# A change to a kernel

A Trainium2 kernel in raw Bass. Each change is traced through the code before it is run; then its result is given, and at the end why.

## The inputs

From the reference program:

~~~python
D_MODEL = 1024
BATCH = 1
SEQ = 256
DEPTH = 2
D_BRANCH = 512
M_HEADS = 4
M_HEAD_DIM = D_BRANCH // M_HEADS
M_CHUNK = 64
M_CONV = 4
R_BLOCKS = 8
R_BLOCK_DIM = D_BRANCH // R_BLOCKS
R_CONV = 4
R_C = 8.0
A_HEADS = 8
A_HEAD_DIM = D_BRANCH // A_HEADS
IDX_HEADS = 8
IDX_DIM = 64
TOPK_MAX = 256
Q_BLOCK = 128
ROPE_THETA = 10000.0
D_FF = 3 * D_MODEL
FFN_CONV = 3
EPS = 1e-6
IN_SPLITS = (
    2 * D_BRANCH,
    D_BRANCH,
    D_BRANCH,
    M_HEADS,
    M_HEADS,
    D_BRANCH,
    D_BRANCH,
    D_BRANCH,
    D_BRANCH,
    D_BRANCH,
    IDX_HEADS * IDX_DIM,
    IDX_DIM,
    IDX_HEADS,
    3 * D_MODEL,
)
N_IN = sum(IN_SPLITS)
DEPTH_2 = 1
D_MIX = 2 * D_MODEL
D_SSD = D_MIX // 2
D_SC = D_MIX - D_SSD
SSD_HEADDIM = 64
SSD_HEADS = D_SSD // SSD_HEADDIM
SSD_GROUPS = 4
SSD_HPG = SSD_HEADS // SSD_GROUPS
SSD_STATE = 128
SSD_CONV = 4
D_XBC = D_SSD + 2 * SSD_GROUPS * SSD_STATE
CHUNK = 128
SC_GROUPS = 16
SC_CONV = 3
N_META = 16
META_PAD = CHUNK - N_META
def setup_inputs(seed=0):
    out = dict(first_inputs(seed))
    for name, value in second_inputs(seed + 1).items():
        if name != "x":
            out[name + "_2"] = value
    return out
def setup_inputs(seed=0):
    import zlib
    import numpy as np
    out = dict(_drawn_inputs(seed))
    spreads = {}
    factors = {'mlstm_i_bias': 64.0,
     'rglru_b_a': 7.557,
     'rglru_b_x': 3.866,
     'ssd_norm_2': 10.044,
     'sc_norm_2': 11.072,
     'router_group_b_2': 24.818,
     'router_expert_b_2': 39.574,
     'norm_final_2': 8.067,
     'mlstm_conv_b': 2.917,
     'mlstm_norm': 2.784,
     'ssd_conv_b_2': 3.128,
     'norm_ffn_2': 7.451}
    for name, (base, spread) in spreads.items():
        noise = np.random.default_rng([zlib.crc32(name.encode()), seed]).standard_normal(out[name].shape)
        drawn = base * np.exp(spread * noise) if base else spread * noise
        out[name] = __import__('jax').numpy.asarray(drawn.astype(out[name].dtype))
    for name, factor in factors.items():
        out[name] = (out[name] * factor).astype(out[name].dtype)
    return out
~~~

## The kernel

This version passes the check below. Parts that the changes do not touch are left out, as marked.

~~~python
import math
from contextlib import ExitStack
import numpy as np
import concourse.bass as bass
from concourse import mybir
F32 = mybir.dt.float32
F32R = mybir.dt.float32r
I32 = mybir.dt.int32
ALU = mybir.AluOpType
ACT = mybir.ActivationFunctionType
AX_X = mybir.AxisListType.X
P = 128
T = 256
D = 1024
KT = D // P
DEPTH = 2
DB = 512
NB = DB // P
# ... lines 19 to 21 left out
HEADS_A = 8
# ... lines 23 to 27 left out
M_NORM, M_CW, M_CB, M_G, M_RW, M_RB, M_BA, M_BX, M_LAM, M_IB, M_FB, M_N = (
    0, 8, 40, 48, 52, 68, 72, 76, 80, 84, 85, 86)
F_CW, F_CB, F_NORM, F_N = 0, 72, 96, 104
# ... lines 31 to 84 left out
Q_NFIN, Q_NMIX, Q_CW, Q_CB, Q_D, Q_G, Q_SW, Q_SG, Q_NFF, Q_NOUT, Q_DT, Q_AL, Q_RB, Q_N = (
# ... lines 86 to 106 left out
COUNT = dict(
    hi_ready=PER_LAYER, lo_ready0=PER_LAYER // RING, lo_ready1=PER_LAYER // RING, lo_ready2=PER_LAYER // RING,
    group_done=G_LAYER, evac_act=EV_ACT, evac_dve=EV_DVE,
    landed0=16 * PER_LAYER // RING, landed1=16 * PER_LAYER // RING, landed2=16 * PER_LAYER // RING,
    par_w=64, small_landed=64, small_hi=1, small_lo=1, small_done=1,
    squares=8, squares_added=2, sum_done=2, std_ready=2, scaled=8, act_hi=4, act_lo=4, x_ready=8,
    u_hi=4, u_lo=4, ff_scaled=N_FF, ff_up=N_FF,
    conv_tap=6, silu_done=4,
    lam_abs=1, lam_exp=1, lam_ready=1, lru_gates=2, lru_i=1, lru_in=1, lru_a=1, lru_ratio=1, lru_root=1,
# ... lines 116 to 122 stand in the diff
)
def program(nc, xT, positions, par_1, consts, w_in, w_a, w_x, w_branch, w_out, ffn_up, ffn_down,
            par_2, mask_2, metaT, w_in_2, w_out_2, w_group, w_expert, e_gate, e_up, e_down, out):
    ctx = ExitStack()
    with ctx:
        first, second, mid, moe = ExitStack(), ExitStack(), ExitStack(), ExitStack()
        def sb(name, shape, dt=F32, scope=ctx):
            return scope.enter_context(nc.sbuf_tensor(name, shape, dt))
        psum = [ctx.enter_context(nc.psum_tensor(f"bank{i}", [P, 512], F32)) for i in range(8)]
        main = psum[0:2]
        sem = {n: ctx.enter_context(nc.semaphore(n)) for n in COUNT}
# ... lines 134 to 149 left out
        act_h = sb("act_h", [P, KT, T], F32R, first)
        act_l = sb("act_l", [P, KT, T], F32R, first)
# ... lines 152 to 154 left out
        pm = [par_all[:, l, 0:M_N] for l in range(DEPTH)]
        pf = [par_all[:, l, M_N:M_N + F_N] for l in range(DEPTH)]
        wa = sb("wa", [P, NB, P], scope=first)
        wx = sb("wx", [P, NB, P], scope=first)
        lam8 = sb("lam8", [P, 2, NB], scope=first)
        y_h = [sb(f"y_h{i}", [P, NB, T], F32R, first) for i in range(2)]
        y_l = [sb(f"y_l{i}", [P, NB, T], F32R, first) for i in range(2)]
        work = sb("work", [P, 62 * T], scope=first)
# ... lines 163 to 171 left out
        p2 = second.enter_context(nc.sbuf_tensor("p2", [P, Q_N], F32, side="right"))
        w_route = second.enter_context(nc.sbuf_tensor("w_route", [P, KT, 20], F32, side="right"))
        nff_m = second.enter_context(nc.sbuf_tensor("nff_m", [P, KT], F32, side="right"))
# ... lines 175 to 208 left out
        def at(kb, *shape):
            n = int(np.prod(shape))
            tile, kb = (work_b, kb - 57) if 57 <= kb < 73 else (work, kb - 16 if kb >= 73 else kb)
            o = int(kb * T)
            ap = tile[:, o:o + n]
            if len(shape) == 1:
                return ap
            names = "abcd"[:len(shape)]
            return ap.rearrange(f"p ({' '.join(names)}) -> p {' '.join(names)}",
                                **{a: s for a, s in zip(names[1:], shape[1:])})
        ident = cst[:, K_ID:K_ID + P]
        rot = cst[:, K_ROT:K_ROT + P]
        norm_f = at(0, KT, T)
        qi = at(0, NB, T)
        rope_in = [at(4, 2, T), at(6, 2, T)]
        prob = at(0, HEADS_A, T)
        q_c, k_c = at(8, NB, T), at(12, NB, T)
        v_c = at(16, 2, DB)
        ki = at(20, T)
# ... lines 228 to 234 stand in the diff
        mqk = at(49, 2 * NB, T)
        mv = at(57, 2, DB)
        mo = at(61, NB, T)
        e_m, w_m = at(65, 384), at(66.5, 384)
        em_b, den_b, h_m, c_m, s_m, std_m = (at(68 + i, T) for i in range(6))
        gate = at(74, NB, T)
        small_raw = at(74, KT, P)
        small_h = y_h[1][:].rearrange("p b t -> p (b t)").rearrange("p (k m) -> p k m", k=KT)
        small_l = y_l[1][:].rearrange("p b t -> p (b t)").rearrange("p (k m) -> p k m", k=KT)
        u_sq, u_std, u_r = at(16, KT, T), at(24, T), at(25, T)
        ff_in = at(33, 2, T)
        sums_std, sums_r = at(65, T), at(66, T)
        f_row, t0, t1, t2, t3, g_row = (work[0:4, (50 + i) * T:(51 + i) * T] for i in range(6))
        rope_ki, f_in, ki_sin = at(49, T), at(50, T), at(51, T)
        iw = tiny[0:12, 0:T]
        m_row, em_r = tiny[0:4, T:2 * T], tiny[0:4, 2 * T:3 * T]
        lt = [tiny[:, 768 + 4 * i:772 + 4 * i] for i in range(5)]
        aw = tiny[:, 800:824].rearrange("p (s j) -> p s j", s=2)
        top8, a_max, a_sum, a_neg = (tiny[:, 824 + 8 * i:832 + 8 * i] for i in range(4))
        spare, spare_act = tiny[:, 856:857], tiny[:, 857:858]
        hid_f, ff_c, ff_g = at(0, 2, T), at(2, 2, T), at(4, 2, T)
        hid_h, hid_l = y_h[0], y_l[0]
        merge_t = [at(8, 2, T), at(10, 2, T)]
        y_attn = at(45, NB, T)
# ... lines 259 to 333 left out
        def need(eng, name, L, k):
            v = L * COUNT[name] + k
            if not isinstance(v, int) or v > 0:
                eng.wait_ge(sem[name], v)
        class Own:
# ... lines 339 to 343 left out
            def settle(self):
                self.eng.wait_ge(self.sem, self.base + self.k)
# ... lines 346 to 352 left out
        def lower_done(eng, L, c, n=0):
# ... lines 354 to 356 left out
        def slot_free(eng, L, c, n=0):
# ... lines 358 to 528 left out
        def _(pool):
# ... lines 530 to 559 left out
            nc.gpsimd.tensor_tensor(w_route[:], w_route[:], p2[:, Q_NFF:Q_NFF + KT].unsqueeze(2)
                                    .to_broadcast([P, KT, 20]), ALU.mult).then_inc(sem["moe_consts"], 1)
# ... lines 562 to 571 left out
        def _(act):
            own = Own(act, "own_act")
            A = nc.scalar.activation
            def split(L, c, n=0):
                need(act, landed(c), L, 16 * n + 16 * (c // RING + 1))
                slot_free(act, L, c, n)
                nc.scalar.copy(w_hi[c % RING][:], w_raw[c % RING][:]).then_inc(sem["hi_ready"], 1)
            def raw_upper(L, i):
                need(act, "x_ready", L, i + 1)
                for k in (2 * i, 2 * i + 1):
                    ins = A(u_h[:, k, :], x_t[:, k, :], ACT.Copy, scale=pf[L][:, F_NORM + k:F_NORM + k + 1])
                ins.then_inc(sem["u_hi"], 1)
            def raw_square(L, i):
                A(u_sq[:, 2 * i:2 * i + 2, :], x_t[:, 2 * i:2 * i + 2, :], ACT.Square).then_inc(sem["squares"], 1)
            def raw_deviation(L):
                own(A(spare_act, eps[:], ACT.Sqrt))
                need(act, "sum_done", L, 2)
                A(u_std, psum[7][:, 0:T], ACT.Sqrt, bias=eps[:], scale=1.0 / D).then_inc(sem["std_ready"], 1)
            def norm(L):
                own(A(spare_act, eps[:], ACT.Sqrt))
                for i in range(4):
                    need(act, "x_ready", L, 0)
                    A(norm_f[:, 2 * i:2 * i + 2, :], x_t[:, 2 * i:2 * i + 2, :], ACT.Square)\
                        .then_inc(sem["squares"], 1)
                need(act, "sum_done", L, 1)
                A(sums_std, psum[7][:, 0:T], ACT.Sqrt, bias=eps[:], scale=1.0 / D).then_inc(sem["std_ready"], 1)
                for i in range(4):
                    need(act, "scaled", L, 2 * i + 2)
                    nc.scalar.copy(act_h[:, 2 * i:2 * i + 2, :], norm_f[:, 2 * i:2 * i + 2, :])\
                        .then_inc(sem["act_hi"], 1)
            def evacuate(L, c):
# ... lines 603 to 608 left out
                if kind in ("rx", "mqk"):
                    dst, w, b, n = (lru_x, M_RW + 3 * 4, M_RB, 0) if kind == "rx" else (mqk, M_CW + 3 * 8, M_CB, 2)
                    for h in range(2):
                        j = 2 * i + h
                        ins = A(dst[:, j, :], ps[:, h, :], ACT.Identity, bias=pm[L][:, b + j:b + j + 1],
                                scale=pm[L][:, w + j:w + j + 1])
# ... lines 615 to 621 left out
                elif kind in ("qi", "q", "k"):
# ... lines 623 to 626 left out
                    ins = nc.scalar.copy(rope_in[n % 2], ps)
                elif kind == "v":
                    ins = nc.scalar.copy(v_c[:, :, i * 256:i * 256 + 256], ps)
                elif kind == "mv":
                    ins = nc.scalar.copy(mv[:, :, i * 256:i * 256 + 256], ps)
                elif kind == "mo":
                    ins = A(mo[:, 2 * i:2 * i + 2, :], ps, ACT.Sigmoid)
                elif kind == "gate":
# ... lines 635 to 638 left out
                    ins = A(gate[:, b:b + 2, :], ps, ACT.Tanh, scale=0.5)
                ins.then_inc(sem["evac_act"], 1)
            def silu(L, i):
                need(act, "evac_dve", L, 2 + i + 1)
                A(mqk[:, 2 * i:2 * i + 2, :], mqk[:, 2 * i:2 * i + 2, :], ACT.Silu).then_inc(sem["silu_done"], 1)
            def before(L):
# ... lines 645 to 647 left out
                nc.scalar.copy(small_h, small_raw).then_inc(sem["small_hi"], 1)
                need(act, "lam_abs", L, 1)
                A(lt[1], lt[0], ACT.Exp, scale=-1.0).then_inc(sem["lam_exp"], 1)
            def attention_exp(L, tile, heads):
                width = T if tile == 0 else P
                need(act, "max_ready", L, tile + 1)
                for h in heads:
                    pr = prob[:, h, 0:width]
                    ins = A(pr, pr, ACT.Exp, bias=a_neg[:, h:h + 1], accum_out=a_sum[:, h:h + 1])
                    if h < HEADS_A - 1:
# ... lines 658 to 663 stand in the diff
                s, half = (i // 2, i % 2) if i < 4 else (0, i % 2)
                nc.scalar.copy(prob_t[:, s, 4 * half:4 * half + 4, :],
                               ps[:].rearrange("p (h t) -> p h t", h=4)).then_inc(sem["turned"], 1)
            def mlstm(L, part, h):
                if part == ML_EXP:
                    need(act, "ml_sub", L, h + 1)
                    A(e_m, e_m, ACT.Exp, scale=-1.0).then_inc(sem["ml_exp"], 1)
                    if h >= 1:
                        need(act, "ml_h", L, h)
                    nc.scalar.copy(em_b, psum[6][:, 256:512]).then_inc(sem["ml_emb"], 1)
                if part == ML_SQUARE:
                    need(act, "ml_cent", L, h + 1)
                    A(s_m, c_m, ACT.Square).then_inc(sem["ml_sq"], 1)
                if part == ML_STD:
                    need(act, "ml_var", L, h + 1)
                    if h:
                        need(act, "y_lo", L, 1 + h)
                    A(std_m, psum[5][:, 256:512], ACT.Sqrt, bias=eps[:], scale=1.0 / P).then_inc(sem["ml_std"], 1)
                if part == ML_SPLIT:
                    y_upper(L, 2 + h, y_h[1][:, h, :], std_m)
            def y_upper(L, k, dst, src):
# ... lines 685 to 690 stand in the diff
                    turned(L, i + 1)
                for part, h in mlstm_parts(c, (ML_EXP, ML_SQUARE, ML_STD, ML_SPLIT)):
# ... lines 693 to 704 stand in the diff
                            bank = psum[(4, 2)[gate_i] + b // 2][:, 256 * (b % 2):256 * (b % 2) + 256]
                            ins = A(dst[:, b, :], bank, ACT.Sigmoid, bias=pm[L][:, bias + b:bias + b + 1])
                            if gate_i == 1 and b == NB - 1:
# ... lines 708 to 740 stand in the diff
                        if i >= 2:
# ... lines 742 to 749 stand in the diff
                if c in (MERGE - 1, MERGE):
                    for i in ((0, 1) if c < MERGE else (2, 3)):
                        need(act, "wb_sum", L, 4 + i + 1)
                        nc.scalar.mul(act_h[:, 2 * i:2 * i + 2, :], merged[:, 2 * i:2 * i + 2, :], 0.5)\
                            .then_inc(sem["merged_hi"], 1)
            def ffn_gate(L, n):
                need(act, "ff_scaled", L, n + 1)
                for h in range(2):
                    j = 2 * n + h
                    ins = A(ff_c[:, h, :], ff_in[:, h, :], ACT.Identity,
                            bias=pf[L][:, bass.ds(F_CB + j, 1)], scale=pf[L][:, bass.ds(F_CW + 48 + j, 1)])
# ... lines 761 to 767 left out
            def ffn_hidden(L, n):
# ... lines 769 to 771 left out
                nc.scalar.copy(hid_h[:, 0:2, :], hid_f).then_inc(sem["ff_hi"], 1)
# ... lines 773 to 814 left out
            def split_2(c):
                need(act, landed(c), DEPTH, 16 * (c // RING + 1))
                slot_free_2(act, c)
                nc.scalar.copy(w_hi[c % RING][:], w_raw[c % RING][:]).then_inc(sem["hi_ready"], 1)
            def deviation(n, out, width, bank=psum[7]):
                need(act, "sum_done", DEPTH, n + 1)
                A(out, bank[:, 0:width], ACT.Sqrt, bias=eps[:], scale=1.0 / D).then_inc(sem["std_ready"], 1)
            def upper_2(n, width):
                for i in range(4):
                    need(act, "scaled", DEPTH, 8 * n + 2 * i + 2)
                    nc.scalar.copy(act2_h[:, 2 * i:2 * i + 2, 0:width], norm_f2[:, 2 * i:2 * i + 2, 0:width])\
                        .then_inc(sem["act_hi"], 1)
            def evacuate_2(c):
                kind, i = SECTION_2[c]
                for half in range(2):
# ... lines 830 to 835 left out
                    if kind in ("x", "B", "C"):
                        dst, k = {"x": (xs, j), "B": (b_s, 8 + j), "C": (c_s, 12 + j)}[kind]
                        A(dst[:, j, :], ps[:, 0:TM], ACT.Identity, bias=p2[:, Q_CB + k:Q_CB + k + 1],
                          scale=p2[:, Q_CW + 48 + k:Q_CW + 49 + k]).then_inc(sem["tap_2"], 1)
                    elif kind == "z":
                        A(zs[:, j, :], ps[:, 0:T], ACT.Silu).then_inc(sem["ev_act_2"], 1)
                    else:
                        if j == 0:
                            act.wait_ge(sem["cb_ready"], 8)
                        nc.scalar.copy(ch[:, j, :], ps[:, 0:TM]).then_inc(sem["ev_act_2"], 1)
# ... lines 846 to 850 left out
            def ahead_2(c):
                if 11 <= c <= 18:
                    for h in (2 * (c - 11), 2 * (c - 11) + 1):
                        act.wait_ge(sem["decay_sub"], h + 1)
                        A(decay[h % 2], decay[h % 2], ACT.Exp).then_inc(sem["decay_exp"], 1)
                for g in at_step(SSD_STEPS, c, 2):
                    act.wait_ge(sem["ssd_norm"], g + 1)
                    nc.scalar.copy(y2_h[:, 2 * g:2 * g + 2, :], zs[:, 2 * g:2 * g + 2, :]).then_inc(sem["y2_hi"], 1)
                for g in at_step(SSD_STEPS, c, 0):
                    act.wait_ge(sem["ssd_gated"], g + 1)
                    A(gsq, gy, ACT.Square).then_inc(sem["ssd_sq"], 1)
# ... lines 862 to 869 left out
                for i in at_step(SC_STEPS, c, 1):
                    act.wait_ge(sem["sc_sum"], i + 1)
                    A(sc_s[i % 2], psum[4 + i % 2][:].rearrange("p (b t) -> p b t", b=2), ACT.Sqrt, bias=eps[:],
                      scale=1.0 / 64).then_inc(sem["sc_std"], 1)
                for i in at_step(SC_STEPS, c, 0):
                    act.wait_ge(sem["ev_dve_2"], evacuations_2(20 + i + 1, True))
                    A(sc_s[i % 2], v_sc[:, 2 * i:2 * i + 2, :], ACT.Square).then_inc(sem["sc_sq"], 1)
            def side_2(c):
                if c == 1:
# ... lines 879 to 881 left out
                    A(a_col[0:HEADS_S, :], p2[0:HEADS_S, Q_AL:Q_AL + 1], ACT.Exp).then_inc(sem["a_exp"], 1)
                    act.wait_ge(sem["dt_abs"], 1)
                    A(rows2[2], rows2[1], ACT.Exp, scale=-1.0).then_inc(sem["dt_exp"], 1)
                if c == 2:
# ... lines 886 to 888 left out
                    nc.scalar.copy(rows_h[:], decay_row[:, META:TM]).then_inc(sem["rows_hi"], 1)
# ... lines 890 to 905 left out
            def moe_upper(i):
                moe_land_done(act, i)
                moe_slot_free(act, i)
                nc.scalar.copy(hi_m[i % SPLITS], raw_m[i % RAWS]).then_inc(sem["hi_ready"], 1)
# ... lines 910 to 914 left out
            def moe_hidden(e):
                need(act, "turn_done", DEPTH, TURNED_MOE + e + 1)
                nc.scalar.copy(hidden[e][0], psum[2][:].rearrange("p (f t) -> p f t", f=4)).then_inc(sem["ff_hi"], 1)
            def moe_out(q):
                if q:
                    need(act, "bank_done", DEPTH, 4 * q)
                for b in range(2):
# ... lines 922 to 925 left out
                    nc.scalar.copy(o_h[:, b * 512:b * 512 + 512], psum[3 + b][:]).then_inc(sem["merged_hi"], 1)
# ... lines 927 to 954 left out
            A(token_std, psum[0][:, 40:42], ACT.Sqrt, bias=eps[:], scale=1.0 / D).then_inc(sem["route_act"], 1)
            act.wait_ge(sem["route_dve"], ROUTE_SCALE)
            for n, (half, s) in enumerate(((0, 0), (0, 1), (1, 0), (1, 1))):
                need(act, "turn_done", DEPTH, n + 1)
                A(ut_h[:, s, half * 512:half * 512 + 512], psum[4 + n][:], ACT.Copy, scale=token_r[:, s:s + 1])\
                    .then_inc(sem["turned"], 1)
            act.wait_ge(sem["route_dve"], ROUTE_MAX)
            A(route[0], route[0], ACT.Exp).then_inc(sem["route_act"], 1)
# ... lines 963 to 969 left out
            A(rcol[4], rcol[4], ACT.Exp).then_inc(sem["route_act"], 1)
            for k in range(KT):
                A(xt_h[:, k, 4 * P:SLOTS], psum[4 + k // 4][:, (k % 4) * P:(k % 4) * P + P], ACT.Copy,
                  scale=nff_m[:, k:k + 1]).then_inc(sem["act_hi"], 1)
            for i, (kind, e, half) in enumerate(MOE):
# ... lines 975 to 978 left out
                if (kind, e, half) == ("U", 0, 1):
                    for n in range(3):
# ... lines 981 to 983 left out
                        nc.scalar.copy(slots_t[:, q:q + w, :], psum[(5, 7, 5)[n]][:, 0:w * T]
                                       .rearrange("p (q t) -> p q t", q=w)).then_inc(sem["turned"], 1)
# ... lines 986 to 997 left out
        def _(dve):
# ... lines 999 to 1001 left out
            def step(ins):
                own(ins)
                own.settle()
# ... lines 1005 to 1083 left out
            def before(L):
# ... lines 1085 to 1087 left out
                V.tensor_tensor(small_l, small_raw, small_h.bitcast(F32), ALU.subtract).then_inc(sem["small_lo"], 1)
                lam = pm[L][:, M_LAM:M_LAM + NB]
# ... lines 1090 to 1094 left out
                own(V.tensor_scalar(lam8[:, 0, :], lt[0], 8.0, None, ALU.mult))
                own.settle()
                V.tensor_scalar(lam8[:, 1, :], lt[0], -8.0, None, ALU.mult).then_inc(sem["lam_ready"], 1)
            def rope(L, i):
                dst = (qi, q_c, k_c)[i // 2][:, 2 * (i % 2):2 * (i % 2) + 2, :]
                need(dve, f"rope_swap{i % 2}", L, 64 * (i // 2 + 1))
                own(V.tensor_tensor(rope_sin[i % 2], rope_sin[i % 2],
                                    sin_t[:].unsqueeze(1).to_broadcast([P, 2, T]), ALU.mult))
                own.settle()
                need(dve, "rope_cos", L, i + 1)
                V.tensor_tensor(dst, dst, rope_sin[i % 2], ALU.add).then_inc(sem["rope_done"], 1)
            def rope_key(L):
# ... lines 1107 to 1109 left out
                own(V.tensor_tensor(ki[up, :], rope_ki[up, :], cos_t[up, :], ALU.mult))
                own.settle()
                step(V.tensor_tensor(ki[up, :], ki[up, :], ki_sin[up, :], ALU.add))
                V.tensor_copy(ki[0:64, :], ki[up, :]).then_inc(sem["rope_done"], 1)
            def gate_rows(L, part):
                if part == 0:
                    need(dve, "rows_ready", L, 1)
                    step(V.tensor_copy(f_row, f_in[32:36, :]))
                    STT(t0, f_row, -1.0, f_row, ALU.mult, ALU.max).then_inc(sem["f_abs"], 1)
                    step(V.tensor_scalar(f_row, f_row, 0.0, None, ALU.min))
                if part == 1:
                    need(dve, "f_exp", L, 1)
                    log1p_half(t1, t0, t2, t3)
                if part == 2:
                    step(STT(t0, t2, -2.0, f_row, ALU.mult, ALU.add))
                    step(V.tensor_tensor_scan(g_row, ones[0:4, :], t0, 0.0, ALU.mult, ALU.add))
                    V.tensor_tensor(iw[0:4, :], iw[0:4, :], g_row, ALU.subtract).then_inc(sem["a_row"], 1)
                    need(dve, "a_row", L, 1)
                    step(V.tensor_tensor_scan(m_row, iw[0:4, :], iw[0:4, :], 0.0, ALU.max, ALU.max))
                    V.tensor_tensor(em_r, g_row, m_row, ALU.add).then_inc(sem["m_row"], 1)
                if part == 3:
                    need(dve, "aw_turned", L, 1)
                    ps = psum[5][:, 256:280].rearrange("p (s j) -> p s j", s=2)
                    own(V.tensor_copy(aw[:, :, 0:4], ps[:, :, 0:4]))
                    V.tensor_scalar(aw[:, :, 4:12], ps[:, :, 4:12], 8.0 ** -0.5 * 64.0 ** -0.5, None, ALU.mult)\
                        .then_inc(sem["aw_ready"], 1)
            def index_unit(L, u):
# ... lines 1137 to 1139 left out
                width = T if tile else P
                vis = cst[:, K_VIS:K_VIS + T] if tile else cst[:, K_VIS + P:K_VIS + T]
                for i in (2 * u, 2 * u + 1):
                    need(dve, "idx_relu", L, i + 1)
                    heads = 2 if tile else 4
                    r = relu[i % 2].rearrange("p b t -> p (b t)").rearrange("p (h s) -> p h s", h=heads)
                    for j in range(heads):
                        h = (4 * u if tile else 0) + i % 2 + 2 * j
                        first = h == 0
                        ins = STT(score[:, 0:width], r[:, j, :], aw[:, tile, 4 + h:5 + h],
                                  vis if first else score[:, 0:width], ALU.mult, ALU.add)
# ... lines 1151 to 1155 left out
            def select(L, tile, part):
                width = T if tile else P
                a, b = score[:, 0:width], score_work[:, 0:width]
# ... lines 1159 to 1168 left out
                STT(mask[tile][:, 0:width], b, BIG, vis, ALU.mult, ALU.add).then_inc(sem["mask_ready"], 1)
            def logits(L, u):
                tile = 1 if u < 2 else 0
                need(dve, "mask_ready", L, 1 if tile else 2)
                for i in range(2):
                    need(dve, "att_done", L, 2 * u + i + 1)
                    if u == 2 and i == 0:
                        need(dve, "turned", L, 4)
                    if tile:
                        ps = psum[(4 if u == 1 else 2) + i][:].rearrange("p (h s) -> p h s", h=2)
                        dst = prob[:, 4 * u + i:4 * u + 4:2, :]
                        m = mask[1].unsqueeze(1).to_broadcast([P, 2, T])
                    else:
                        ps = psum[2 + i][:].rearrange("p (h s) -> p h s", h=4)
                        dst = prob[:, i:HEADS_A:2, 0:P]
# ... lines 1184 to 1200 stand in the diff
                ins = V.tensor_copy(y_attn[:, :, tile * P:tile * P + P],
                                    psum[2][:].rearrange("p (b t) -> p b t", b=NB))
                ins.then_inc(sem["pv_out" if n == 0 else "yc_ready"], 1)
            def mlstm(L, part, h):
                if part == ML_ROWS:
                    need(dve, "ml_rows", L, h + 1)
                    mk = cst[:, K_CAUS:K_CAUS + T]
                    if h:
# ... lines 1209 to 1218 left out
                if part == ML_NUM:
# ... lines 1220 to 1223 left out
                    step(V.reciprocal(den_b, den_b))
# ... lines 1225 to 1231 left out
                    STT(c_m, psum[5][:, 0:256], -1.0 / P, h_m, ALU.mult, ALU.add).then_inc(sem["ml_cent"], 1)
                if part == ML_STD:
                    need(dve, "ml_std", L, h + 1)
                    step(V.reciprocal(s_m, std_m))
                    step(STT(c_m, c_m, pm[L][:, M_G + h:M_G + h + 1], s_m, ALU.mult, ALU.mult))
                    V.tensor_tensor(std_m, c_m, mo[:, h, :], ALU.mult).then_inc(sem["y_ready"], 1)
                if part == ML_SPLIT:
                    need(dve, "y_hi", L, 2 + h)
# ... lines 1240 to 1246 stand in the diff
                if c in (16, 22):
                    normalise(L, (c - 16) // 6)
                for part, h in mlstm_parts(c, (ML_EXP, ML_STD, ML_SPLIT)):
# ... lines 1250 to 1270 stand in the diff
                    step(V.tensor_tensor(lru_i, lru_i, lru_t, ALU.mult))
                    for b in range(NB):
                        own(V.tensor_tensor_scan(lru_x[:, b, :], lru_r[:, b, :], lru_i[:, b, :], 0.0,
                                                 ALU.mult, ALU.add))
                    own.settle()
                    V.tensor_tensor(lru_x, lru_x, lru_g, ALU.mult).then_inc(sem["y_ready"], 1)
                if c == 8:
                    rope(L, 3)
                    gate_rows(L, 3)
# ... lines 1280 to 1294 left out
                if c == 19:
                    pv_out(L, 0)
# ... lines 1297 to 1299 left out
                if c == 24:
                    pv_out(L, 1)
                for part, h in mlstm_parts(c, (ML_ROWS, ML_NUM, ML_MEAN)):
                    mlstm(L, part, h)
                if c == 26:
                    need(dve, "yc_hi", L, 1)
                    V.tensor_tensor(y_l[0][:], y_attn, y_h[0][:].bitcast(F32), ALU.subtract)\
                        .then_inc(sem["yc_lo"], 1)
                if c in (MERGE - 1, MERGE):
                    for i in ((0, 1) if c < MERGE else (2, 3)):
                        need(dve, "merged_hi", L, i + 1)
                        STT(act_l[:, 2 * i:2 * i + 2, :], merged[:, 2 * i:2 * i + 2, :], 0.5,
                            act_h[:, 2 * i:2 * i + 2, :].bitcast(F32), ALU.mult, ALU.subtract)\
                            .then_inc(sem["merged_lo"], 1)
            def of_tokens(count):
                return u_r.unsqueeze(1).to_broadcast([P, count, T])
            def ffn_conv(L, n):
# ... lines 1317 to 1320 left out
                for s in (1, 2):
# ... lines 1322 to 1329 left out
                    if s == 1:
                        own.settle()
# ... lines 1332 to 1618 left out
            def route_groups():
# ... lines 1620 to 1625 left out
                V.reciprocal(token_r, token_std).then_inc(sem["route_dve"], 1)
# ... lines 1627 to 1793 left out
        def _(pe):
            mm = nc.tensor.matmul
            def product(out, a_hi, a_lo, b_hi, b_lo, first, last):
                mm(out, a_hi, b_hi, start=first, stop=False, skip_group_check=True)
                mm(out, a_hi, b_lo, start=False, stop=False, skip_group_check=True)
                return mm(out, a_lo, b_hi, start=False, stop=last, skip_group_check=True)
# ... lines 1800 to 1809 left out
            def chunk(L, c):
# ... lines 1811 to 1833 left out
                for m in range(2):
                    for k in range(KT):
# ... lines 1836 to 1844 left out
                        else:
                            cs = slice(m * P, m * P + P)
                            ins = product(o, whi[:, k, cs], wlo[:, k, cs], act_h[:, k, :], act_l[:, k, :],
# ... lines 1848 to 1855 left out
            def mlstm(L, part, h):
                if part == ML_ROWS:
                    if h == 0:
                        need(pe, "em_row", L, 1)
# ... lines 1860 to 1864 left out
                    pick = ident[0:4, h:h + 1].to_broadcast([4, P])
                    mm(psum[6][:, 0:T], pick, m_row, start=True, stop=True)
                    mm(psum[6][:, T:2 * T], pick, em_r, start=True, stop=True)
# ... lines 1868 to 1889 left out
            def attention_scores(L, u):
                tile = 1 if u < 2 else 0
                for i in range(2):
                    heads = range(4 * u + i, 4 * u + 4, 2) if tile else range(i, HEADS_A, 2)
                    width = T if tile else P
# ... lines 1895 to 1897 left out
                    if u == 2:
                        need(pe, "turned", L, 4)
                        need(pe, "pv_out", L, 1)
                    for j, h in enumerate(heads):
                        r = slice(64 * (h % 2), 64 * (h % 2) + 64)
                        ins = mm(psum[(4 if u == 1 else 2) + i][:, j * width:j * width + width],
                                 q_c[r, h // 2, tile * P:tile * P + P], k_c[r, h // 2, 0:width],
                                 start=True, stop=True)
                    ins.then_inc(sem["att_done"], 1)
            def index_scores(L, u):
                tile = 1 if u < 2 else 0
                for i in range(2):
# ... lines 1910 to 1915 left out
                    width = T if tile else P
                    heads = range(4 * u + i, 4 * u + 4, 2) if tile else range(i, HEADS_A, 2)
                    for j, h in enumerate(heads):
                        r = slice(64 * (h % 2), 64 * (h % 2) + 64)
                        ins = mm(psum[2 + i][:, j * width:j * width + width],
                                 qi[r, h // 2, tile * P:tile * P + P], ki[r, 0:width], start=True, stop=True)
                    ins.then_inc(sem["idx_done"], 1)
            def turn_probs(L, i):
                s, half = (i // 2, i % 2) if i < 4 else (0, i % 2)
                need(pe, "prob_ready", L, 1 if i < 4 else 2)
                if i in (2, 3):
                    need(pe, "turned", L, i - 1)
                for j in range(4):
                    ins = nc.tensor.transpose(psum[2 + i % 2][:, j * P:j * P + P],
                                              prob[:, 4 * half + j, s * P:s * P + P], ident)
                ins.then_inc(sem["turn_done"], 1)
            def values(L, n):
                need(pe, "turned", L, 4 if n == 0 else 6)
                if n == 1:
                    need(pe, "pv_out", L, 1)
                spans = (0, 1) if n == 0 else (0,)
                for h in range(HEADS_A):
                    for s in spans:
                        r = 64 * (h % 2)
                        ins = mm(psum[2][r:r + 64, (h // 2) * P:(h // 2) * P + P],
                                 v_c[:, s, h * 64:h * 64 + 64], prob_t[:, s, h, :],
                                 start=s == spans[0], stop=s == spans[-1], skip_group_check=True)
# ... lines 1943 to 1948 stand in the diff
                        for b in range(NB):
# ... lines 1950 to 1960 stand in the diff
                    for s in range(2):
                        ins = nc.tensor.transpose(psum[5][:, 256 + 12 * s:268 + 12 * s], iw[:, s * P:s * P + P],
                                                  ident[0:12, 0:12])
                    ins.then_inc(sem["aw_turned"], 1)
                if c in (8, 9, 10):
                    index_scores(L, c - 8)
                if c in (12, 13):
# ... lines 1968 to 1980 left out
            def ffn_up_part(L, n, part):
# ... lines 1982 to 1992 left out
                for m, k in pairs_first if by_pair else rows_first:
# ... lines 1994 to 1996 left out
                    ins = product(main[part][:, m * T:m * T + T], whi[:, k, cs], wlo[:, k, cs],
                                  u_h[:, k, :], u_l[:, k, :], m == 0 and k == 0, k == KT - 1)
                ins.then_inc(sem["group_done"], 1)
            def ffn_down_part(L, n, first, last):
# ... lines 2001 to 2005 left out
                for m in range(KT):
                    for k in range(2):
                        cs = slice(m * P, m * P + P)
                        ins = product(psum[2 + m // 2][:, (m % 2) * T:(m % 2) * T + T], whi[:, k, cs], wlo[:, k, cs],
# ... lines 2010 to 2034 left out
            def sum_squares(n, width):
                need(pe, "squares_added", DEPTH, n + 1)
                mm(psum[7][:, 0:width], ones[:, 0:P], norm_f2[:, 0, 0:width], start=True, stop=True)\
# ... lines 2038 to 2150 left out
            def route_logits(i):
                pe.wait_ge(sem["x2_ready"], i + 1)
                for s in range(2):
# ... lines 2154 to 2157 left out
                    if i % 2:
                        ins.then_inc(sem["turn_done"], 1)
# ... lines 2160 to 2197 left out
            def slot_tables():
# ... lines 2199 to 2204 left out
                for n in range(3):
# ... lines 2206 to 2214 left out
                    ins.then_inc(sem["turn_done"], 1)
# ... lines 2216 to 2232 left out
            def moe_turn(e):
# ... lines 2234 to 2242 left out
                ins.then_inc(sem["turn_done"], 1)
# ... lines 2244 to 2387 left out
~~~

## The check

Each version is built for the chip and then run in the instruction-level simulator with its race detector on. The run must end, and the outputs must be finite and agree with the reference within bounds. A version can fail by a data race, a semaphore race, a deadlock, NaN or inf, wrong values, a read of memory that it has not written, or a refusal by the build. The simulator fills memory that was never written with NaN and refuses most reads of bytes that still belong to an earlier tile.

## Change 1, to the kernel above

~~~diff
--- before.py
+++ after.py
@@ -116,7 +116,7 @@
     y_ready=5, yc_ready=1, y_hi=5, y_lo=5, yc_hi=1, yc_lo=1,
     rows_ready=1, f_abs=1, f_exp=1, a_row=1, m_row=1, em_row=1, aw_turned=1, aw_ready=1,
     rope_cos=6, rope_swap0=192, rope_swap1=192, ki_swap=32, rope_done=7, idx_done=6, idx_relu=6, idx_used=6, mask_ready=2,
-    att_done=6, logits_ready=6, max_ready=2, prob_exp=2, prob_ready=2, turn_done=6, turned=6, pv_done=2, pv_out=1,
+    att_done=6, logits_ready=6, max_ready=2, prob_exp=2, prob_sum=2, prob_ready=2, turn_done=6, turned=6, pv_done=2, pv_out=1,
     ml_rows=4, ml_sub=4, ml_exp=4, ml_weight=4, ml_num=4, ml_h=4, ml_mean=4, ml_cent=4, ml_sq=4, ml_var=4,
     ml_std=4, ml_emb=4, wb_sum=8, merged_hi=4, merged_lo=4,
     ff_tap=N_FF, ff_conv=N_FF, ff_gelu=N_FF, ff_prod=N_FF, ff_hi=N_FF, ff_lo=N_FF, bank_done=3,
@@ -228,7 +228,7 @@
         score, score_work = at(21, T), at(22, T)
         mask = [at(23.5, P), at(24, T)]
         rope_sin = [at(25, 2, T), at(27, 2, T)]
-        relu = [at(37, 2, T), at(39, 2, T)]
+        relu = [at(57, 2, T), at(59, 2, T)]
         lru_x, lru_g, lru_r, lru_i, lru_t = (at(29 + 4 * i, NB, T) for i in range(5))
         prob_t = at(29, 2, HEADS_A, P)
         merged = at(37, KT, T)
@@ -658,6 +658,14 @@
                         own(ins)
                     else:
                         ins.then_inc(sem["prob_exp"], 1)
+            def normalise(L, n):
+                need(act, "prob_sum", L, n + 1)
+                for h in range(HEADS_A):
+                    pr = prob[:, h, 0:(T, P)[n]]
+                    ins = A(pr, pr, ACT.Copy, scale=a_max[:, h:h + 1])
+                    if h < HEADS_A - 1:
+                        own(ins)
+                ins.then_inc(sem["prob_ready"], 1)
             def turned(L, i):
                 need(act, "turn_done", L, i + 1)
                 ps = psum[2 + i % 2]
@@ -685,6 +693,8 @@
                 need(act, "y_ready", L, k)
                 nc.scalar.copy(dst, src).then_inc(sem["y_hi"], 1)
             def ahead(L, c):
+                if c in (17, 23):
+                    normalise(L, (c - 17) // 6)
                 if c in (18, 19, 24):
                     i = {18: 0, 19: 2, 24: 4}[c]
                     turned(L, i)
@@ -693,12 +703,20 @@
                     mlstm(L, part, h)
             def side(L, c):
                 if c == 14:
+                    need(act, "m_row", L, 1)
+                    A(em_r, em_r, ACT.Exp, scale=-1.0).then_inc(sem["em_row"], 1)
                     attention_exp(L, 0, range(0, 4))
                 if c == 15:
                     attention_exp(L, 0, range(4, 8))
                 if c == 21:
                     attention_exp(L, 1, range(0, 8))
                 if c == 3:
+                    need(act, "small_done", L, 1)
+                    own(A(f_in[32:36, :], psum[6][32:36, 0:T], ACT.Identity, bias=pm[L][32:36, M_FB:M_FB + 1]))
+                    own(nc.scalar.copy(rope_ki[64:128, :], psum[6][64:128, 0:T]))
+                    own.settle()
+                    A(iw, psum[6][0:12, 0:T], ACT.Identity, bias=pm[L][0:12, M_IB:M_IB + 1])\
+                        .then_inc(sem["rows_ready"], 1)
                     for gate_i, dst, bias in ((0, lru_r, M_BA), (1, lru_i, M_BX)):
                         need(act, "lru_gates", L, gate_i + 1)
                         for b in range(NB):
@@ -708,33 +726,22 @@
                                 ins.then_inc(sem["lru_i"], 1)
                             else:
                                 own(ins)
-                    need(act, "small_done", L, 1)
-                    own(A(f_in[32:36, :], psum[6][32:36, 0:T], ACT.Identity, bias=pm[L][32:36, M_FB:M_FB + 1]))
-                    own(nc.scalar.copy(rope_ki[64:128, :], psum[6][64:128, 0:T]))
+                    need(act, "f_abs", L, 1)
+                    A(t1, t0, ACT.Exp, scale=-1.0).then_inc(sem["f_exp"], 1)
+                if c == 4:
                     own.settle()
-                    A(iw, psum[6][0:12, 0:T], ACT.Identity, bias=pm[L][0:12, M_IB:M_IB + 1])\
-                        .then_inc(sem["rows_ready"], 1)
-                if c == 4:
                     need(act, "lam_ready", L, 1)
                     for b in range(NB):
                         own(A(lru_t[:, b, :], lru_r[:, b, :], ACT.Tanh, scale=lam8[:, 1, b:b + 1]))
                     own.settle()
                     for b in range(NB):
-                        ins = A(lru_r[:, b, :], lru_r[:, b, :], ACT.Exp, scale=lam8[:, 0, b:b + 1])
-                        if b == NB - 1:
-                            ins.then_inc(sem["lru_a"], 1)
-                        else:
-                            own(ins)
-                    need(act, "f_abs", L, 1)
-                    A(t1, t0, ACT.Exp, scale=-1.0).then_inc(sem["f_exp"], 1)
+                        own(A(lru_r[:, b, :], lru_r[:, b, :], ACT.Exp, scale=lam8[:, 0, b:b + 1]))
+                    own.settle()
+                    need(act, "lru_in", L, 1)
+                    A(lru_x, lru_r, ACT.Square).then_inc(sem["lru_a"], 1)
                 if c == 5:
                     need(act, "lru_ratio", L, 1)
                     A(lru_t, lru_t, ACT.Sqrt).then_inc(sem["lru_root"], 1)
-                if c == 7:
-                    need(act, "m_row", L, 1)
-                    A(em_r, em_r, ACT.Exp, scale=-1.0).then_inc(sem["em_row"], 1)
-                if c == 8:
-                    y_upper(L, 1, y_h[0][:], lru_x)
                 if c in (8, 9, 10):
                     for i in (2 * (c - 8), 2 * (c - 8) + 1):
                         need(act, "idx_done", L, i + 1)
@@ -742,8 +749,11 @@
                             need(act, "idx_used", L, i - 1)
                         A(relu[i % 2], psum[2 + i % 2][:].rearrange("p (b t) -> p b t", b=2), ACT.Relu)\
                             .then_inc(sem["idx_relu"], 1)
-                if 13 <= c <= 16:
-                    silu(L, c - 13)
+                if c == 10:
+                    y_upper(L, 1, y_h[0][:], lru_x)
+                if c == 16:
+                    for i in range(4):
+                        silu(L, i)
                 if c == 26:
                     need(act, "yc_ready", L, 1)
                     nc.scalar.copy(y_h[0][:], y_attn).then_inc(sem["yc_hi"], 1)
@@ -1184,17 +1194,14 @@
                         m = mask[0].unsqueeze(1).to_broadcast([P, 4, P])
                     STT(dst, ps, 64.0 ** -0.5, m, ALU.mult, ALU.add).then_inc(sem["logits_ready"], 1)
             def row_max(L, n):
+                need(dve, "prob_ready", L, n)
                 width = T if n == 0 else P
                 need(dve, "logits_ready", L, 4 + 2 * n)
                 step(V.reduce_max(a_max, prob[:, :, 0:width], AX_X))
                 V.tensor_scalar(a_neg, a_max, -1.0, None, ALU.mult).then_inc(sem["max_ready"], 1)
             def normalise(L, n):
-                width = T if n == 0 else P
                 need(dve, "prob_exp", L, n + 1)
-                step(V.reciprocal(a_max, a_sum))
-                V.tensor_tensor(prob[:, :, 0:width], prob[:, :, 0:width],
-                                a_max.unsqueeze(2).to_broadcast([P, HEADS_A, width]), ALU.mult)\
-                    .then_inc(sem["prob_ready"], 1)
+                V.reciprocal(a_max, a_sum).then_inc(sem["prob_sum"], 1)
             def pv_out(L, n):
                 need(dve, "pv_done", L, n + 1)
                 tile = 1 - n
@@ -1240,7 +1247,7 @@
                     V.tensor_tensor(y_l[1][:, h, :], std_m, y_h[1][:, h, :].bitcast(F32), ALU.subtract)\
                         .then_inc(sem["y_lo"], 1)
             def ahead(L, c):
-                if c == 9:
+                if c == 12:
                     need(dve, "y_hi", L, 1)
                     V.tensor_tensor(y_l[0][:], lru_x, y_h[0][:].bitcast(F32), ALU.subtract)\
                         .then_inc(sem["y_lo"], 1)
@@ -1250,21 +1257,19 @@
                     mlstm(L, part, h)
             def side(L, c):
                 if c == 3:
+                    gate_rows(L, 0)
                     need(dve, "lru_i", L, 1)
                     V.tensor_tensor(lru_i, lru_i, lru_x, ALU.mult).then_inc(sem["lru_in"], 1)
+                    gate_rows(L, 1)
                 if c == 4:
-                    gate_rows(L, 0)
                     need(dve, "lru_a", L, 1)
-                    need(dve, "lru_in", L, 1)
-                    step(V.tensor_tensor(lru_x, lru_r, lru_r, ALU.mult))
                     STT(lru_t, lru_x, 1.0, lru_t, ALU.add, ALU.mult).then_inc(sem["lru_ratio"], 1)
+                    gate_rows(L, 2)
                 if c == 5:
                     rope(L, 0)
                     rope_key(L)
-                    gate_rows(L, 1)
                 if c == 6:
                     rope(L, 1)
-                    gate_rows(L, 2)
                 if c == 7:
                     rope(L, 2)
                     need(dve, "lru_root", L, 1)
@@ -1943,6 +1948,11 @@
                 ins.then_inc(sem["pv_done"], 1)
             def side(L, c):
                 if c == 3:
+                    need(pe, "small_lo", L, 1)
+                    for k in range(KT):
+                        ins = product(psum[6][:, 0:T], small_h[:, k, :], small_l[:, k, :], act_h[:, k, :],
+                                      act_l[:, k, :], k == 0, k == KT - 1)
+                    ins.then_inc(sem["small_done"], 1)
                     need(pe, "evac_dve", L, 2)
                     need(pe, "par_w", L, 64)
                     for w, bank in ((wa, 4), (wx, 2)):
@@ -1950,11 +1960,6 @@
                             ins = mm(psum[bank + b // 2][:, T * (b % 2):T * (b % 2) + T], w[:, b, :], lru_x[:, b, :],
                                      start=True, stop=True)
                         ins.then_inc(sem["lru_gates"], 1)
-                    need(pe, "small_lo", L, 1)
-                    for k in range(KT):
-                        ins = product(psum[6][:, 0:T], small_h[:, k, :], small_l[:, k, :], act_h[:, k, :],
-                                      act_l[:, k, :], k == 0, k == KT - 1)
-                    ins.then_inc(sem["small_done"], 1)
                 if c == 8:
                     need(pe, "a_row", L, 1)
                     need(pe, "lru_i", L, 1)
~~~

### Trace

1. Hunks in order.
 - `COUNT`: new semaphore `prob_sum=2`.
 - `relu` moves from `at(37)`/`at(39)` to `at(57)`/`at(59)`.
 - Scalar: new `normalise`, eight in-place Copies on `prob` scaled by `a_max`, ending in `prob_ready`.
 - Scalar `ahead`: calls it at c 17 and 23.
 - Scalar `side`: `em_r` Exp goes from 7 to 14, the small-row copies go before the gate sigmoids, `f_exp` goes from 4 to 3, a Square into `lru_x` carries `lru_a`, `y_upper` goes from 8 to 10, and all `silu` calls go to 16.
 - Vector: `row_max` gains a `prob_ready` wait. `normalise` keeps only the reciprocal. `y_lo` of the first branch goes from 9 to 12. `gate_rows` 0, 1, 2 go from steps 4, 5, 6 to 3, 3, 4. The square leaves.
 - Tensor `side(3)`: the bank 6 product goes before the gate matmuls in banks 2 to 5.

2. Does step 3 form a cycle? Tensor waits `small_lo`, which the Vector engine raises in `before`, then raises `small_done`. Scalar waits `small_done`, writes `f_in`, `rope_ki` and, after `own.settle()`, `iw` with `rows_ready`. Vector `gate_rows(L, 0)` waits `rows_ready` 1 and raises `f_abs`. Tensor raises `lru_gates` twice, Scalar's sigmoids end in `lru_i`, then Scalar waits `f_abs`, already on its way, and raises `f_exp`. Vector waits `lru_i`, raises `lru_in`, then waits `f_exp`. Every wait points at something issued earlier on the other engine, so there is no cycle.

3. Are the `lru_r` sigmoids complete when Tanh reads them? All four carry `own`; only the last of `lru_i` carries `lru_i`. The settle that stood in the small block now precedes the sigmoids, but `own.settle()` opens c 4. The Trainium skill, on the Vector engine, warns that the pipe drain does not make a same-engine read-after-write safe and reports the same for a Scalar result, so this settle matters. It is present.

4. Square into `lru_x`. Earlier readers are the gate matmuls (`lru_gates` waited twice by Scalar at c 3) and Vector's `lru_i * lru_x` (`need(act, "lru_in", L, 1)` directly before). Its source `lru_r` is settled after the four Exps. Vector then waits `lru_a` and computes `(lru_x + 1) * lru_t`; the Tanh into `lru_t` was settled earlier. The arithmetic is unchanged: a squared, plus one, times the tanh.

5. Vector lost `need(dve, "lru_in", L, 1)`. At c 7 it reads `lru_i`, its own earlier product. `lru_a` is raised only after Scalar has waited `lru_in`, so waiting `lru_a` at c 4 still orders that product. The scan overwriting `lru_x` comes after `lru_root`, hence after the `lru_ratio` read.

6. `gate_rows(L, 2)` reads `t2` and `f_row`. `f_row` is written under `step`. `t2` comes from `log1p_half`, whose body is left out. Formerly `rope(L, 1)` with its `own.settle()` stood between parts 1 and 2; now the `lru_a` wait and one STT do, and neither covers the last write of `log1p_half`. Whether that helper settles its final write cannot be read here. Overwriting `t0` is safe against Scalar's read, which ended before `f_exp`, which part 1 waits on. `a_row` and `m_row` simply come earlier; `rope_key` uses partitions 64 to 127 of the shared rows, while the gate rows use 0 to 3.

7. `em_r` Exp at 14. Its input is covered by `m_row` 1. Its reader is Tensor `ML_ROWS` at h 0, which waits `em_row`. A deadlock needs that part to stand before Scalar reaches 14. The schedule is left out; the old `silu` calls ran at 13 to 16, so the heads' query and key blocks were not ready before about 15. No printed reader of `em_r` is earlier.

8. Silu at 16: its waits are `evac_dve` 3, 4, 5, 6, and the last was already waited at c 16. Only the first three come later, by up to three steps. Head 0 needs blocks 0 and 4, and block 4 is in `silu` 2, formerly step 15. Consumers at exactly step 15 would be at risk, but none is printed.

9. `relu` at 57 to 61 lies in `work_b`, exactly on `mv`. [P,2,T] twice is 4T, and `mv` is 2 times 512, also 4T, so it is in bounds. It is written by Scalar and read by Vector at 8 to 10. The `mv` evacuation would need those reads done. Scalar waits `max_ready` at c 14, which follows `mask_ready` and all index sums, so an `mv` chunk after 14 is safe; one at 10 or 11 would race. The section table is left out. The first ten chunks are plausibly rx, its gate, qi, q and k, given `rope` at 5 to 8; `silu` at 13 onward fits mqk next, leaving 10 and 11 to v or mv. Undecided by printed lines, though mv late is natural.

10. Why the move is needed: `lru_i` is 37 to 41. With `y_upper` after the relus at c 10, the `y_ready` wait no longer shields `lru_i` at c 8. The new place removes that overlap. `lru_x` at 29 stays until `prob_t` is written at 18.

11. `y_upper` at 10 and Vector's `y_lo` at 12: `y_hi` 1 is raised at 10 and waited at 12. The `prob_t` copy at 18 follows `turn_done`, `prob_ready` and `prob_sum`, raised by Vector at 16 after that subtraction. The branch products that consume `y_l[0]` come with the gates; `y_h[0]` is reused at 26, so nothing shows use by 11.

12. Normalisation. The Exps end in `prob_exp`; Vector waits n+1, writes `a_max` and raises `prob_sum`. Scalar at 17 waits `prob_sum` 1 and scales `prob[:, h, 0:256]`; at 23, width 128 with value 2. The earlier seven Exps carry only `own`, but their order before the last follows Scalar's strict FIFO and the `prob_exp` handshake that goes through Vector. `ACT.Copy` with a [P,1] scale is used elsewhere with `pf`, and the Trainium skill allows per-partition scale pointers on ScalarE.

13. `a_max` reuse: `row_max(n)` waits `prob_ready` n, so for n 1 it follows all eight Copies of n 0; for layer 1, n 0 it waits 2. The old `prob_exp` path guards `a_neg`. Is it circular? `prob_ready` 1 depends on `prob_sum` 1 from c 16, before the second `row_max`, since tile 0 logits wait `turned` 4. No cycle.

14. Tensor `turn_probs(0)` waits `prob_ready` 1, now raised at Scalar `ahead(17)`. Scalar's matching `turned(L, 0)` is at 18, so turning at 17 or 18 fits. `prob_ready` 2 at 23 precedes `turned(L, 4)` at 24.

15. Bank 6 before the gates: the sources `small_h`, `small_l`, `act_h`, `act_l` are covered by `small_lo` and the earlier chunks. Bank 6's next printed writer, `ML_ROWS`, waits `em_row`, which Scalar raises after reading bank 6. Banks 2 to 5 are read before `lru_i`, which Tensor waits at c 8.

16. Weighing. No printed line shows a fault. The riskiest access is the Square into `lru_x`, closed by `need(act, "lru_in", L, 1)`. Open items are the `mv` section order under `relu` (a race if early) and the tail of `log1p_half`. Every handshake that is visible has been carried along with its move, so a pass is the forecast.

Verdict before the run: it passes the check (chance of passing: 77 in 100).

### Result

The version passed the check.

## Why change 1 passed

A near version failed with a data race:

~~~text
RaceCondition: Single-core race (core 0)
READ(work) without proper synchronization with prior op WRITE(work) which is Activation instruction #31, but this READ is only synchronized with Activation instructions through #30.
Prior Instruction I-898 : ACT Activation wait:S[lru_gates]>=1 out=[dt.float32@work_set+9472:[[15872, 128], [1, 256]]] in=[dt.float32@bank4_set:[[512, 128], [1, 256]], dt.float32@par_all_set+72:[[380, 128], [1, 1]], 1, 0] func=ActivationFunctionType.Sigmoid  update:S[own_act]++1
[cut]
~~~

From that version to this one:

~~~diff
--- before.py
+++ after.py
@@ -229,5 +229,5 @@
         mask = [at(23.5, P), at(24, T)]
         rope_sin = [at(25, 2, T), at(27, 2, T)]
-        relu = [at(37, 2, T), at(39, 2, T)]
+        relu = [at(57, 2, T), at(59, 2, T)]
         lru_x, lru_g, lru_r, lru_i, lru_t = (at(29 + 4 * i, NB, T) for i in range(5))
         prob_t = at(29, 2, HEADS_A, P)
@@ -730,4 +730,5 @@
                     A(t1, t0, ACT.Exp, scale=-1.0).then_inc(sem["f_exp"], 1)
                 if c == 4:
+                    own.settle()
                     need(act, "lam_ready", L, 1)
                     for b in range(NB):
~~~

The easiest place to break is `lru_r`. In the kernel before the change, the four `lru_r` sigmoids carry only `own`, and the `own.settle()` in the small-row block, which came after them, protected the Tanh at c 4. Change 1 moves that block, settle included, ahead of the sigmoids. The version holds because c 4 now opens with its own `own.settle()`.

The near version lacks that line. Its prior write goes to `work_set+9472`, and 9472 = 37 * 256, so it is `lru_r` block 0. `lru_gates>=1`, bank 4 and bias column 72 (`M_BA`) agree. The message does not name the read; it is likely the first Tanh, `A(lru_t[:, b, :], lru_r[:, b, :], ACT.Tanh, ...)`. "Through #30" fits the `iw` copy just before the sigmoid, whose `rows_ready` returns to Scalar through Vector's `f_abs`. `lam_ready` covers no sigmoid.

The deciding rule, with that Tanh as the read, is that a read on the same engine still needs a wait that covers the earlier write, or an explicit drain; the message itself says only that the read is not synchronised with the sigmoid. The Trainium skill, on VectorE, agrees: it measured such stale reads on trn2, a ScalarE accumulator used as the next `scale` among them. This Tanh pair on a chip is not run.

The trace in hindsight. The forecast was right, and step 3 decided it: it saw the settle move ahead of the sigmoids and found the new one at c 4.

Step 10 is false: "`lru_i` is 37 to 41". With `at(29 + 4 * i, NB, T)`, `lru_r` is 37 to 41 and `lru_i` 41 to 45, so the old `relu` lay on `lru_r`, which the c 7 scan reads.

Step 9 claims "all index sums"; the printed lines show this of `max_ready` 1 only through `mask_ready` 1, for tile 1, units 0 and 1. Where unit 2 sits is left out.

Steps 6, 7, 8, 9 and 11 rested on left-out lines or guesses. The pass settles, for the simulator, the `log1p_half` tail, the `mv` order, `em_row` and the late `silu`.

To carry over. When a block holding a same-engine settle is moved ahead of other instructions, check which later reads on that engine relied on it for those instructions' writes, and that a new settle stands before them.
